# A change to a kernel

A Trainium2 kernel in raw Bass. Each change is traced through the code before it is run; then its result is given, and at the end why.

## The inputs

From the reference program:

~~~python
D_MODEL = 1024
BATCH = 1
SEQ = 512
DEPTH = 2
GRID_W = 64
CTX_LEN = 256
HEAD_DIM = 128
N_HEADS = D_MODEL // HEAD_DIM
N_KV_HEADS = N_HEADS // 4
Q_GROUP = N_HEADS // N_KV_HEADS
Q_BLOCK = 128
ATTN_SCALE = HEAD_DIM ** -0.5
ROPE_THETA = 10000.0
ROPE_PAIRS = HEAD_DIM // 4
CONV_WIDTH = 31
CONV_CH = D_MODEL
POOL_WINDOWS = (2, 4, 8, 16)
POOL_GROUPS = len(POOL_WINDOWS)
POOL_CH = D_MODEL
POOL_GROUP_CH = POOL_CH // POOL_GROUPS
N_BRANCH = 3
D_FF = 2816
FFN_CONV_WIDTH = 3
N_MOD = 6
ATTN_W = N_HEADS * HEAD_DIM
KV_W = N_KV_HEADS * HEAD_DIM
Q_END = ATTN_W
K_END = Q_END + KV_W
V_END = K_END + KV_W
CONV_END = V_END + 2 * CONV_CH
POOL_END = CONV_END + POOL_CH
D_IN = POOL_END + N_BRANCH * D_MODEL
DEEPNORM_ALPHA = (2 * DEPTH) ** 0.25
DEEPNORM_BETA = (8 * DEPTH) ** -0.25
LN_EPS = 1e-5
RMS_EPS = 1e-6
PLE_DIM = 256
EPS = 1e-6
MLA_HEADS = 4
MLA_Q_RANK = 384
MLA_KV_RANK = 256
MLA_NOPE = 128
MLA_ROPE = 64
MLA_V = 128
MLA_WIDTH = MLA_HEADS * MLA_V
GLA_HEADS = 4
def setup_inputs(seed=0):
    out = dict(first_inputs(seed))
    for name, value in second_inputs(seed + 1).items():
        if name != "x":
            out[name + "_2"] = value
    return out
def setup_inputs(seed=0):
    import zlib
    import numpy as np
    out = dict(_drawn_inputs(seed))
    spreads = {}
    factors = {'ctx': 8.0,
     'c_ctx': 5.424,
     'b_ada': 4.355,
     'b_in': 8.0,
     'q_gain': 8.0,
     'k_gain': 8.0,
     'conv_dw_b': 8.0,
     'conv_ln_g': 8.0,
     'conv_ln_b': 8.0,
     'conv_pw_b': 8.0,
     'pool_scale': 6.181,
     'b_out': 7.228,
     'ffn_dw_b': 8.0,
     'ln_mix_2': 2.744,
     'mla_q_norm_2': 8.0,
     'mla_kv_norm_2': 8.0,
     'gla_b_gate_fwd_2': 3.775,
     'gla_b_gate_bwd_2': 3.639,
     'gla_out_norm_2': 5.497,
     'ple_norm_2': 200.0,
     'final_norm_2': 21.588}
    for name, (base, spread) in spreads.items():
        noise = np.random.default_rng([zlib.crc32(name.encode()), seed]).standard_normal(out[name].shape)
        drawn = base * np.exp(spread * noise) if base else spread * noise
        out[name] = jnp.asarray(drawn.astype(out[name].dtype))
    for name, factor in factors.items():
        out[name] = (out[name] * factor).astype(out[name].dtype)
    return out
~~~

## The kernel

This version passes the check below. Parts that the changes do not touch are left out, as marked.

~~~python
import concourse.bass as bass
from concourse import mybir
from contextlib import ExitStack, contextmanager
P = 128
D = 1024
CH = D // P
SEQ, CTX = 512, 256
TOK = SEQ + CTX
LAYERS = 2
HEADS, KV_HEADS, GROUP = 8, 2, 4
TAPS = 31
PAD = TAPS // 2
# ... lines 13 to 19 left out
ATTN_SCALE = float(P) ** -0.5
LN_EPS, RMS_EPS = 1e-5, 1e-6
UNIT = 8 * P
SLOTS = 4
MLA_HEADS, MLA_ROPE = 4, 64
MLA_SCALE = float(128 + MLA_ROPE) ** -0.5
Q_CH, KV_CH = 3, 2
GLA_HEADS, GLA_PAIRS, GLA_C = 4, 2, 64
GLA_CHUNKS = SEQ // GLA_C
GLA_TAU = 16.0
IN2_UNITS = 19
UQ_ENDS = (1, 3, 5, 9, 13)
U_CQ, U_CKV, U_KR, U_LR, U_GQ, U_GK, U_GA, U_GG = 0, 3, 5, 6, 7, 9, 11, 15
# ... lines 33 to 44 left out
B_Q, B_K, B_V, B_CONV, B_GATE_IN, B_POOL, B_MERGE = 0, 8, 10, 12, 20, 28, 36
STAGES = []
for _l in range(LAYERS):
# ... lines 48 to 56 stand in the diff
    STAGES += [((_l, "u"), 2, (4, 4, 0, 0)), ((_l, "mix"), 0, (4, 4, 0, 0)), ((_l, "gate2"), 2, (4, 4, 0, 0)),
               ((_l, "gate1"), 2, (4, 4, 0, 0)), ((_l, "pw"), 2, (4, 4, 0, 0)), ((_l, "out"), 2, (4, 4, 0, 0)),
               ((_l, "ln1"), 0, (0, 0, 1, 1))]
    for _p, _n in enumerate(FF_PARTS):
        STAGES += [((_l, f"up{_p}"), _n // 2, (_n, _n, 0, 0)), ((_l, f"down{_p}"), 2, (4, 4, 0, 0))]
    STAGES += [((_l, "ln2"), 0, (0, 0, 1, 1))]
# ... lines 63 to 76 stand in the diff
for _key, _rounds, _uses in STAGES:
    RING[_key], USE[_key] = _r, list(_u)
# ... lines 79 to 88 left out
def at(buf, start, n):
    return buf[:, start:start + n] if isinstance(start, int) else buf[:, bass.ds(start, n)]
def two_blocks(nc, weights, ada_w, pool_w, vec1_d, vec2_d, gla_w_d, x_d, cond_d, ple_d, pos_d, consts_d, rope_d,
               masks_d, x_mid, out):
    f32, f32r, i32 = mybir.dt.float32, mybir.dt.float32r, mybir.dt.int32
    ALU, ACT, AX = mybir.AluOpType, mybir.ActivationFunctionType, mybir.AxisListType
    ctx = ExitStack()
    with ctx:
# ... lines 97 to 100 left out
        X = sb("x", CH * TOK)
        XH = sb("act_hi", CH * TOK, f32r)
        XL = sb("act_lo", CH * TOK, f32r)
# ... lines 104 to 107 left out
        TMP = sb("tmp", 2 * TOK)
# ... lines 109 to 112 left out
        MOD = sb("mod", LAYERS * N_MOD * CH * 2)
# ... lines 114 to 116 left out
        IDENT, PERM, ONES = sb("ident", P), sb("perm", P), sb("ones", P)
        RC = sb("inv_counts", 4 * 16)
        INVF = sb("inv_freq", 1)
        SMALL = sb("small", 48)
# ... lines 121 to 124 left out
        with nc.sbuf_tensor("arena", [P, ARENA_N], f32) as AR:
# ... lines 126 to 128 left out
        PS = ctx.enter_context(nc.psum_tensor("ps", [P, SLOTS * 1024], f32))
        ADA_PS = 3 * 1024 + 512
# ... lines 131 to 142 stand in the diff
        QN, KN, VV, PT2, DIAG2, R1, R2 = M0, M0 + 2048, M0 + 4096, M0 + 6144, M0 + 8192, M0 + 8448, M0 + 8960
        RIN2 = KN
        GF, GQI, GKI, GQX, GKS, GKT, GST, GAM = (M0, M0 + 1024, M0 + 2048, M0 + 3072, M0 + 4096, M0 + 5120,
                                                 M0 + 6144, M0 + 8192)
        SG2 = M0
        loaded = sem("params_loaded")
        tables_loaded = sem("second_block_params_loaded")
        raw_landed = [sem("raw_landed0"), sem("raw_landed1")]
        ada_landed = [sem(f"ada_landed{s}") for s in range(ADA_SLOTS)]
        units_split = sem("units_split")
        units_used = sem("units_used")
        tile_free = [sem(f"tile_free{s}") for s in range(SLOTS)]
        hi_done = sem("gpsimd_hi_done")
        paced = [sem("scalar_paced"), sem("gpsimd_paced")]
        stored = sem("output_stored")
# ... lines 158 to 169 stand in the diff
                              nm + "_out": 8})
        for d in "01":
            per_layer.update({"gate_mm" + d: 2, "soft" + d: 6, "logs" + d: 2, "exp" + d: 4, "k_state" + d: 2, "kt_mm" + d: 2,
                              "upd_mm" + d: 2, "states" + d: 1, "gla_in" + d: 5, "a_mm" + d: 4, "o_mm" + d: 4})
        def on(l, name):
            if (l // LAYERS, name) not in named:
                named[l // LAYERS, name] = sem(f"block{l // LAYERS}_{name}")
            return named[l // LAYERS, name]
        def at_least(l, name, n):
            return on(l, name), n + per_layer[name] if l % LAYERS else n
        def v1(l, name, i=0, n=1):
            return at(VEC1T, l * N_VEC1 + VEC1[name] + i, n)
# ... lines 182 to 190 left out
        def taken(l, st, t, k):
            return k + USE[l, st][t] + 1
        def emptied(l, st, t, k):
# ... lines 194 to 199 stand in the diff
        @block.sync
        def _(sp):
            for dst, src in ((VEC1T, vec1_d), (COND, cond_d), (X, x_d), (IDENT, consts_d[0]), (PERM, consts_d[1]),
                             (ONES, consts_d[2])):
# ... lines 204 to 210 stand in the diff
                sp.dma_start(RAW[:, (s % 2) * UNIT:(s % 2 + 1) * UNIT],
                             weights[bass.ds(r * SLOTS + s, 1)].rearrange("o p n -> p (o n)")).then_inc(raw_landed[s % 2], 16)
            def unit_loads(r0, r1):
                with sp.Fori(r0, r1) as r:
# ... lines 215 to 226 stand in the diff
            sp.dma_start(VEC2T[:, :], vec2_d).then_inc(tables_loaded, 16)
            sp.dma_start(GLA_W[:, :], gla_w_d).then_inc(tables_loaded, 16)
            sp.dma_start(MASK[:, :], masks_d).then_inc(tables_loaded, 16)
# ... lines 230 to 236 stand in the diff
                    for s in range(SLOTS):
# ... lines 238 to 244 stand in the diff
            sp.wait_ge(*at_least(2 * LAYERS, "y", CH))
            sp.dma_start(out, X[:, :].rearrange("p (c t) -> p c t", c=CH)[:, :, 0:SEQ]).then_inc(stored, 16)
            sp.wait_ge(stored, 16)
            sp.wait_ge(*at_least(0, "x_saved", 16))
        @block.gpsimd
        def _(pool):
            ones = CST[:, 2:3].to_broadcast([P, UNIT])
            pool.wait_ge(*at_least(0, "consts", 1))
            def split_unit(r, s):
                raw, w = RAW[:, (s % 2) * UNIT:(s % 2 + 1) * UNIT], slice(s * UNIT, (s + 1) * UNIT)
                pool.wait_ge(raw_landed[s % 2], r * 32 + (16 * (s // 2) + 16))
                pool.sem_inc(paced[1], 1)
# ... lines 257 to 266 left out
        def _(pe):
# ... lines 268 to 289 left out
            def layer_norm_sums(l, nm, sp_, ready, credit):
                pe.wait_ge(tile_free[2], taken(l, nm, 2, 0))
                for c in range(CH):
                    pe.wait_ge(*at_least(l, ready, credit + c + 1))
                    last = channel_sum(2, X[:, c * TOK:(c + 1) * TOK], sp_, c == 0, c == CH - 1)
                last.then_inc(on(l, nm + "_mean"), 1)
                square_sums(l, nm, sp_, 3)
            def square_sums(l, nm, sp_, slot, n=CH):
                pe.sem_inc(on(l, nm + "_sq_used"), 2)
                pe.wait_ge(tile_free[slot], taken(l, nm, slot, 0))
                for c in range(n):
# ... lines 301 to 337 stand in the diff
                def after(i, s):
                    for q in range(n):
                        a = first + s * n + q
                        pe.wait_ge(ada_landed[a % ADA_SLOTS], i * (SLOTS * n // ADA_SLOTS * 16) + (a // ADA_SLOTS + 1) * 16)
                        ada_unit(i * (2 * SLOTS * n) + 2 * a, a % ADA_SLOTS)
                return after
            def head_norm(l, st, c, s, k_use, sp2):
# ... lines 345 to 347 left out
                pe.wait_ge(tile_free[2], taken(l, st, 2, k))
                channel_sum(2, TMP[:, (s % 2) * TOK:(s % 2 + 1) * TOK], sp2, True, True).then_inc(on(l, "norm_ms"), 1)
# ... lines 350 to 352 left out
            def block1(l):
# ... lines 354 to 378 left out
                    pe.wait_ge(tile_free[s], taken(l, "kv", s, 0))
# ... lines 380 to 383 left out
                for t in range(TOK // P):
                    if t % 4 == 0:
                        pe.wait_ge(tile_free[t // 4], taken(l, "kv", t // 4, 1))
                    for n, (w, act) in enumerate(((WH, XH), (WH, XL), (WL, XH))):
                        for k in range(CH):
                            slot = 2 + k // 4
                            last = nc.tensor.matmul(PS[:, t * 256:(t + 1) * 256],
                                                    act[:, k * TOK + t * P:k * TOK + (t + 1) * P],
                                                    w[:, slot * UNIT + (k % 4) * 256:slot * UNIT + (k % 4 + 1) * 256],
                                                    start=(n == 0 and k == 0), stop=(n == 2 and k == CH - 1))
                    if t == 3:
                        last.then_inc(on(l, "v_mm"), 1)
                        head_norm(l, "kv", HEADS + 1, 1, 0, BOTH)
                last.then_inc(units_used, 2)
# ... lines 398 to 420 stand in the diff
                layer_norm_sums(l, "cln", sp_, "conv_out", 0)
                if l == 0:
                    pe.wait_ge(tile_free[3], taken(0, "ada_rest", 3, 0))
                linear(l, "u", 2, sp_, after=after.get("u"))
                pe.wait_ge(*at_least(l, "pool_w", 16))
                for g in range(4):
                    pe.wait_ge(*at_least(l, "pooled", 2 * g + 2))
                    for o in range(2):
                        pe.wait_ge(tile_free[o], taken(l, "mix", o, g))
# ... lines 430 to 447 left out
            def block2(l):
# ... lines 449 to 499 left out
                for n, c in enumerate((0, 1, U_KR)):
                    pe.wait_ge(tile_free[n % 2], emptied(l, "uq", n, 2) if n < 2 else emptied(l, "in", c % 2, c // 2))
                    pe.wait_ge(tile_free[n], taken(l, "rope", n, 0))
# ... lines 503 to 520 stand in the diff
                every = slice(0, P)
                for d in range(2):
                    for p in range(GLA_PAIRS):
                        pe.wait_ge(tile_free[p], taken(l, f"gla_gate{d}", p, 0))
                        g0 = (l - LAYERS) * 256 + p * P
                        nc.tensor.matmul(ps(p, 0, SEQ), GLA_W[32 * d:32 * d + 16, g0:g0 + P],
                                         AR[32 * d:32 * d + 16, U + U_LR * SEQ:U + (U_LR + 1) * SEQ], start=True, stop=True)\
                            .then_inc(on(l, f"gate_mm{d}"), 1)
                    for p in range(GLA_PAIRS):
                        pe.wait_ge(*at_least(l, f"k_state{d}", p + 1))
                        pe.wait_ge(tile_free[p], taken(l, f"gla_kt{d}", p, 0))
# ... lines 532 to 536 left out
                    for p in range(GLA_PAIRS):
                        pe.wait_ge(tile_free[p], taken(l, f"gla_upd{d}", p, 0))
                        for n in range(GLA_CHUNKS):
                            t, rows = n // 2, slice(64 * (n % 2), 64 * (n % 2) + 64)
                            for e in range(2):
                                k0 = GKT + p * SEQ + t * P + 64 * e
# ... lines 543 to 617 left out
        def _(act):
            def tmp(u, n):
                return TMP[:, u * TOK:u * TOK + n]
# ... lines 621 to 646 left out
            def layer_norm_squares(l, nm, W):
                squares(l, nm, W, lambda i, s: act.wait_ge(*at_least(l, nm + "_centered", i * SLOTS + s + 1)), 3, 1.0 / D, EPS[0], LN_R)
# ... lines 649 to 654 left out
            def evacuate(l, st, rounds, dst, func, bias, before=None):
                W = width(l)
                with act.Fori(0, rounds) as i:
                    for s in range(SLOTS):
# ... lines 659 to 661 left out
                        act.sem_inc(paced[0], 1)
                        nc.scalar.activation(dst(i, s, W), ps(s % 2, 0, W), func, bias=v1(l, "b_in", i * SLOTS + (bias + s)))\
                            .then_inc(tile_free[s % 2], 1)
            def scaled_residual(l, st, gate, bias, dst, done, first):
                with act.Fori(0, 2) as i:
                    for s in range(SLOTS):
                        act.wait_ge(units_used, unit_done(l, st, i, s))
                        act.wait_ge(*at_least(l, done, i * SLOTS + (first + s + 1)))
                        act.sem_inc(paced[0], 1)
                        for j, (a, b) in enumerate(spans(l)):
                            last = nc.scalar.activation(AR[:, dst + s * TOK + a:dst + s * TOK + b], ps(s % 2, a, b), ACT.Identity,
# ... lines 673 to 685 stand in the diff
                    act.wait_ge(on(0, "mod"), 1)
                    with act.Fori(0, CH // 2) as i:
                        for u in range(2):
                            act.wait_ge(*at_least(l, "h_lo", i * 2 + u + 1))
                            act.sem_inc(paced[0], 1)
                            for dst, c0 in ((tmp(u, TOK), None), (XH, (i * 2 + u) * TOK)):
                                for j, (a, b) in enumerate(BOTH):
                                    last = nc.scalar.activation(dst[:, a:b] if c0 is None else at(dst, c0 + a, b - a),
                                                                at(X, (i * 2 + u) * TOK + a, b - a), ACT.Identity,
                                                                bias=at(MOD, i * 4 + mod(0, 0, u, j), 1),
                                                                scale=at(MOD, i * 4 + mod(0, 1, u, j), 1))
# ... lines 697 to 703 left out
                    nc.scalar.activation(tmp(t, w), ps(t, 0, w), ACT.Square, bias=v1(l, "b_in", c)).then_inc(on(l, "norm_sq"), 1)
# ... lines 705 to 727 left out
                with act.Fori(0, 4) as i:
                    for u in range(2):
                        act.wait_ge(units_used, unit_done(l, "conv", i, 2 * u))
                        act.sem_inc(paced[0], 1)
                        nc.scalar.activation(at(X, (i * 2 + u) * TOK, W), ps(0, 0, W), ACT.Identity,
                                             bias=v1(l, "b_in", i * 2 + (B_CONV + u))).then_inc(tile_free[0], 1)
                        act.wait_ge(units_used, unit_done(l, "conv", i, 2 * u + 1))
                        act.sem_inc(paced[0], 1)
                        nc.scalar.activation(at(AR, B0 + (i * 2 + u) * TOK, W), ps(1, 0, W), ACT.Sigmoid,
# ... lines 737 to 764 stand in the diff
                    act.wait_ge(*at_least(l, "mixed", 2 * (c // 2) + 2))
                    nc.scalar.activation(AR[:, B0 + c * TOK:B0 + c * TOK + W], ps(c % 2, 0, W), ACT.Copy,
                                         scale=v1(l, "pool_scale", c)).then_inc(tile_free[c % 2], 1)
                evacuate(l, "gate2", 2, lambda i, s, w: AR[:, SG + s * TOK:SG + s * TOK + w], ACT.Sigmoid, B_MERGE + 2 * CH,
                         lambda i, s: act.wait_ge(*at_least(l, "sg_free", i * SLOTS + s + 1)))
                with act.Fori(0, CH) as c:
                    act.wait_ge(*at_least(l, "cln_scaled", c + 1))
                    x = at(X, c * TOK, W)
                    act.sem_inc(paced[0], 1)
                    nc.scalar.activation(x, x, ACT.Silu, bias=v1(l, "cln_b", c)).then_inc(on(l, "cact"), 1)
# ... lines 775 to 815 left out
            def block2(l):
# ... lines 817 to 855 left out
                for j in range(14):
# ... lines 857 to 859 left out
                    else:
                        act.wait_ge(*at_least(l, "uq_mm", sum(m not in UQ_ENDS for m in range(j + 1))))
# ... lines 862 to 869 stand in the diff
                    def gate(g, p):
                        return AR[:, g + p * SEQ:g + (p + 1) * SEQ]
                    for p in both:
                        act.wait_ge(*at_least(l, f"gate_mm{d}", p + 1))
                        nc.scalar.activation(gate(GQI, p), ps(p, 0, SEQ), ACT.Abs, bias=v2(l - LAYERS, bias, p)).then_inc(on(l, f"soft{d}"), 1)
                    act.wait_ge(*at_least(l, f"soft{d}", 2))
                    for p in both:
                        nc.scalar.activation(gate(GQI, p), gate(GQI, p), ACT.Exp, scale=-1.0).then_inc(on(l, f"soft{d}"), 1)
                    act.wait_ge(*at_least(l, f"soft{d}", 4))
                    for p in both:
                        nc.scalar.activation(gate(GQI, p), gate(GQI, p), ACT.Ln, bias=CST[:, 2:3]).then_inc(on(l, f"soft{d}"), 1)
                    for p in both:
# ... lines 882 to 887 left out
                        nc.scalar.activation(SMALL[:, 24 + 8 * p:32 + 8 * p], SMALL[:, 8 + 8 * p:16 + 8 * p], ACT.Exp,
                                             scale=1.0 / GLA_TAU).then_inc(on(l, f"exp{d}"), 1)
# ... lines 890 to 923 left out
        def _(dve):
            V = nc.vector
            def tmp(u, n):
                return TMP[:, u * TOK:u * TOK + n]
            def split(hi, lo, src):
                V.tensor_copy(hi, src)
                dve.drain()
                return V.tensor_tensor(lo, src, hi.bitcast(f32), ALU.subtract)
# ... lines 932 to 985 left out
            def modulation(l, m0, m1):
                n = (m1 - m0) * CH
                a = mod(l, m0, 0, 0)
                V.tensor_tensor(streams(MOD, a, 2 * n), streams(PS, ADA_PS + a, 2 * n),
                                v1(l, "b_ada", m0 * CH, n).unsqueeze(2).to_broadcast([P, n, 2]), ALU.add)
# ... lines 991 to 994 left out
                        V.tensor_scalar(MOD[:, a:a + 2 * CH], MOD[:, a:a + 2 * CH], 1.0, None, ALU.add)
# ... lines 996 to 1029 stand in the diff
                V.memset(AR[:, PADB:PADB + TW], 0.0)
                dve.drain()
                with dve.Fori(0, CH // 2) as i:
                    for u in range(2):
                        c = i * 2 + u
                        dve.wait_ge(tile_free[0], emptied(l, "conv", 0, c))
                        dve.wait_ge(tile_free[1], emptied(l, "conv", 1, c))
# ... lines 1037 to 1039 left out
                        last.then_inc(on(l, "glu"), 1)
# ... lines 1041 to 1093 left out
            def block1(l):
# ... lines 1095 to 1100 left out
                V.tensor_scalar(BG[:, 0:HEADS], v1(l, "b_in", B_Q, HEADS), v1(l, "q_gain"), None, ALU.mult)
                V.tensor_scalar(BG[:, HEADS:HEADS + KV_HEADS], v1(l, "b_in", B_K, KV_HEADS), v1(l, "k_gain"), None, ALU.mult)
                dve.drain().then_inc(on(l, "qk_bias"), 1)
                dve.sem_inc(on(l, "h_lo"), 2)
                dve.sem_inc(on(l, "norm_done"), 2)
# ... lines 1106 to 1111 left out
                def head_norm(st, c, s, k, src, w):
                    q, t1, t2 = (at(AR, a, SEQ) for a in (src, T1 + (s % 2) * SEQ, T2 + (s % 2) * SEQ))
# ... lines 1114 to 1125 left out
                    V.tensor_tensor(q, t1, AR[:, r0:r0 + SEQ], ALU.mult).then_inc(on(l, "norm_done"), 1)
                with dve.Fori(0, 2) as i:
                    for s in range(SLOTS):
                        head_norm("q", i * SLOTS + s, s, i * SLOTS + s, (i * SLOTS + s) * TOK + Q0, W)
# ... lines 1130 to 1145 stand in the diff
                inverse_root(l, "cln", W)
                scale(l, "cln", "cln_g", W)
                pool_windows(l, W)
                with dve.Fori(0, 2) as i:
                    for s in range(SLOTS):
                        q, b = at(AR, Q0 + (i * SLOTS + s) * TOK, W), at(AR, B0 + (i * SLOTS + s) * TOK, W)
                        dve.wait_ge(tile_free[s % 2], emptied(l, "gate2", s % 2, use(i, s)))
# ... lines 1153 to 1262 left out
            def block2(l):
# ... lines 1264 to 1284 left out
                t1, t2 = AR[:, R1:R1 + SEQ], AR[:, R2:R2 + SEQ]
                for n, c in enumerate((0, 1, U_KR)):
                    x = AR[:, U + c * SEQ:U + (c + 1) * SEQ]
                    dve.wait_ge(*at_least(l, "rope_sw", n + 1))
                    dve.drain()
                    V.tensor_tensor(t1, x, AR[:, COS2:COS2 + SEQ], ALU.mult)
                    V.tensor_tensor(t2, ps(n, 0, SEQ), AR[:, SIN2:SIN2 + SEQ], ALU.mult).then_inc(tile_free[n], 1)
# ... lines 1292 to 1304 stand in the diff
                def u_(c):
                    return AR[:, U + c * SEQ:U + (c + 1) * SEQ]
                def chunks(a):
                    return a.rearrange("p (n c) -> p n c", c=GLA_C)
                starts = TMP[:, 0:SEQ]
# ... lines 1310 to 1313 left out
                for d in range(2):
                    bias = "b_gate_f" if d == 0 else "b_gate_b"
# ... lines 1316 to 1363 left out
                    for t in range(4):
# ... lines 1365 to 1367 left out
                        for e in range(2):
                            dst = AR[:, GAM + (t % 2) * 512:GAM + (t % 2 + 1) * 512].rearrange("p (a e i) -> p a e i", a=2, e=2)[:, :, e, :]
                            last = V.copy_predicated(dst, MASK[:, d * P:(d + 1) * P].unsqueeze(1).to_broadcast([P, 2, P]),
                                                     ps(t % 2, e * 512, e * 512 + 256).rearrange("p (a i) -> p a i", a=2))
                        last.then_inc(tile_free[t % 2], 1)
                dve.wait_ge(tile_free[1], emptied(l, "gla_ms", 1, 0))
                V.reciprocal(AR[:, GQX:GQX + 4 * SEQ], AR[:, GQX:GQX + 4 * SEQ])
                for h in range(GLA_HEADS):
                    dve.drain()
                    i_ = V.scalar_tensor_tensor(t1, PS[:, 2048 + h * 512:2048 + (h + 1) * 512], v2(l - LAYERS, "out_norm"),
# ... lines 1378 to 1384 left out
                    split(XH[:, c0:c0 + SEQ], XL[:, c0:c0 + SEQ], t1).then_inc(on(l, "y_lo"), 1)
# ... lines 1386 to 1458 left out
        kv = [_packed(np, ukv[:, :, :P].reshape(KV_CH * P, -1)), _rows(np, ukv[:, :, P:].reshape(KV_CH * P, -1))]
# ... lines 1460 to 1487 left out
    ada_w = np.concatenate([_units(np, a["w_ada"][l]) for l in range(LAYERS)])
# ... lines 1489 to 1521 left out
~~~

## The check

Each version is built for the chip and then run in the instruction-level simulator with its race detector on. The run must end, and the outputs must be finite and agree with the reference within bounds. A version can fail by a data race, a semaphore race, a deadlock, NaN or inf, wrong values, a read of memory that it has not written, or a refusal by the build. The simulator fills memory that was never written with NaN and refuses most reads of bytes that still belong to an earlier tile.

## Change 1, to the kernel above

~~~diff
--- before.py
+++ after.py
@@ -48,9 +48,9 @@
     if _l == 0:
         STAGES += [((_l, "ada"), 0, (0, 0, 0, 1))]
     STAGES += [((_l, "q"), 2, (4, 4, 8, 8)), ((_l, "kv"), 1, (2, 2, 2, 2)), ((_l, "conv"), 4, (8, 8, 0, 0)),
-               ((_l, "gate0"), 2, (4, 4, 0, 0)), ((_l, "attn"), 0, (24, 16, 16, 16))]
+               ((_l, "gate0"), 2, (4, 4, 0, 0)), ((_l, "attn"), 0, (16, 16, 32, 16))]
     if _l == 0:
-        STAGES += [((_l, "attn_ctx"), 0, (16, 8, 8, 8))]
+        STAGES += [((_l, "attn_ctx"), 0, (8, 8, 16, 8))]
     STAGES += [((_l, "cln"), 0, (0, 0, 1, 1))]
     if _l == 0:
         STAGES += [((_l, "ada_rest"), 0, (0, 0, 0, 1))]
@@ -63,14 +63,14 @@
 for _l in range(LAYERS, 2 * LAYERS):
     STAGES += [((_l, "rms1"), 0, (0, 0, 1, 0)), ((_l, "in"), 5, (10, 9, 0, 0)), ((_l, "rmsq"), 0, (1, 1, 0, 0)),
                ((_l, "gv"), 1, (0, 0, 1, 1)), ((_l, "uq"), 2, (7, 7, 0, 0)), ((_l, "rope"), 0, (1, 1, 1, 0)),
-               ((_l, "mla"), 0, (12, 8, 8, 8))]
+               ((_l, "mla"), 0, (8, 8, 16, 8))]
     for _d in range(2):
         STAGES += [((_l, f"gla_gate{_d}"), 0, (1, 1, 0, 0)), ((_l, f"gla_kt{_d}"), 0, (1, 1, 0, 0)),
                    ((_l, f"gla_upd{_d}"), 0, (1, 1, 0, 0)), ((_l, f"gla_a{_d}"), 0, (2, 2, 0, 0))]
     STAGES += [((_l, "gla_o"), 0, (0, 0, 1, 1)), ((_l, "gla_ms"), 0, (1, 1, 0, 0)), ((_l, "w_out"), 2, (4, 4, 0, 0)),
                ((_l, "rms2"), 0, (0, 0, 1, 0)), ((_l, "pg"), 2, (4, 4, 0, 0)), ((_l, "pp"), 1, (4, 4, 0, 0))]
 STAGES += [((2 * LAYERS, "rms"), 0, (0, 0, 1, 0))]
-ADA_FIRST, ADA_SLOTS = 2 * CH, 2
+ADA_FIRST, ADA_SLOTS = 2 * CH, 4
 ADA_LATER = (("u", 3), ("gate2", 3), ("gate1", 3), ("pw", 1))
 RING, USE = {}, {}
 _r, _u = 0, [0] * SLOTS
@@ -131,12 +131,14 @@
         def ps(s, a=0, b=None):
             return PS[:, s * 1024 + a:s * 1024 + b]
         Q0, B0, K0, V0, SCR = 0, CH * TOK, 2 * CH * TOK, 2 * CH * TOK + 2 * TOK, 2 * CH * TOK + 2 * TOK + 1536
-        ADA0 = K0
-        LN_R = V0 + 512
+        def ada_slot(s, k=0, n=UNIT):
+            a = s * UNIT + k
+            return AR[:, K0 + a:K0 + a + n] if s < 3 else TMP[:, k:k + n]
+        LN_R = SCR
         RIN, T1, T2, COS, SIN = SCR, SCR + 1536, SCR + 2560, SCR + 3584, SCR + 4096
         PADB, ACC0, ACC1 = SCR, SCR + TW, SCR + 2 * TW
         POOLW = SCR + 3 * TW
-        QS, PT, DIAG = SCR, SCR + 1536, SCR + 4608
+        PT, DIAG = SCR, SCR + 4608
         SG, PWT = SCR, SCR
         APAD, CV, GT, FT = 2 * CH * TOK, 2 * CH * TOK + 1544, 2 * CH * TOK + 3088, 2 * CH * TOK + 4624
         U, COS2, SIN2, M0 = 0, IN2_UNITS * SEQ, IN2_UNITS * SEQ + SEQ, IN2_UNITS * SEQ + 2 * SEQ
@@ -158,12 +160,12 @@
         named = {}
         per_layer = dict(
             qk_bias=1, h_t=0, h_hi=8, h_lo=10, rope_table=16, norm_sq=10, norm_ms=12, swapped=10, norm_done=12, v_mm=1,
-            glu=8, taps=CH * TAPS, conv_out=8, attn_q=8, attn_s=32, attn_max=32, attn_diag=32, attn_t=34, attn_o=9,
+            glu=8, taps=CH * TAPS, conv_out=8, attn_s=32, attn_max=32, attn_diag=32, attn_t=32, attn_o=16,
             pool_w=16, q_gated=8, pooled=8, mixed=8, sg_free=20 - 8, merged=8, cact=8, cact_hi=8, cact_lo=8, x_back=16,
             m=8, m_hi=8, m_lo=8, res1=12, res2=28, apad=1, h2_t=8, h2_hi=8, h2_lo=8, ff_conv=FF_CH, ff_silu=FF_CH,
             g_split=FF_CH,
             u_t=8, u_hi=8, u_lo=8, rmsq_sq=5, rmsq_sq_used=7, c_t=5, c_hi=5, c_lo=5, uq_mm=9, rope_sw=3, roped=3, mla_s=16, mla_max=16,
-            mla_diag=16, mla_t=18, mla_o=5, o_sq=4, o_ms=4, y_lo=8, u2_t=8, u2_hi=8, u2_lo=8, p_raw=16,
+            mla_diag=16, mla_t=16, mla_o=8, o_sq=4, o_ms=4, y_lo=8, u2_t=8, u2_hi=8, u2_lo=8, p_raw=16,
             p_split=2, pp_mm=6, h_out=8)
         for nm in ("cln", "ln1", "ln2", "rms1", "rms2"):
             per_layer.update({nm + "_mean": 1, nm + "_centered": 8, nm + "_sq": 8, nm + "_sq_used": 10, nm + "_scaled": 8,
@@ -194,6 +196,12 @@
             return k + USE[l, st][t] + 2
         def use(i, s):
             return i * 2 + s // 2
+        def diagonal(st, it):
+            a = (DIAG2 if st == "mla" else DIAG) + (it % 2) * P
+            return AR[:, a:a + P]
+        def turned(st, m, k, nk):
+            a = (PT2 if st == "mla" else PT) + ((m % 2) * nk + k) * 2 * P
+            return AR[:, a:a + 2 * P]
         def mod(l, m, c, j):
             return c * 2 + ((l * N_MOD + m) * CH * 2 + j)
         block = ctx.enter_context(nc.Block())
@@ -204,7 +212,7 @@
                 sp.dma_start(dst[:, :], src).then_inc(loaded, 16)
             sp.dma_start(RC[:, :], consts_d[3][:, 0:64]).then_inc(loaded, 16)
             def ada_load(n, slot):
-                sp.dma_start(at(AR, ADA0 + slot * UNIT, UNIT), ada_w[bass.ds(n, 1)].rearrange("o p n -> p (o n)"))\
+                sp.dma_start(ada_slot(slot), ada_w[bass.ds(n, 1)].rearrange("o p n -> p (o n)"))\
                   .then_inc(ada_landed[slot], 16)
             def unit_load(r, s):
                 sp.wait_ge(units_split, r * SLOTS + s - 1)
@@ -215,12 +223,12 @@
                     for s in range(SLOTS):
                         unit_load(r, s)
             for s in range(ADA_SLOTS):
-                sp.dma_start(at(AR, ADA0 + s * UNIT, UNIT), ada_w[s]).then_inc(ada_landed[s], 16)
+                sp.dma_start(ada_slot(s), ada_w[s]).then_inc(ada_landed[s], 16)
             for s in range(2):
                 sp.dma_start(RAW[:, s * UNIT:(s + 1) * UNIT], weights[s]).then_inc(raw_landed[s], 16)
             with sp.Fori(1, ADA_FIRST // ADA_SLOTS) as r:
                 for s in range(ADA_SLOTS):
-                    sp.wait_ge(on(0, "ada_used"), r * ADA_SLOTS + s - 1)
+                    sp.wait_ge(on(0, "ada_used"), r * ADA_SLOTS + (s - ADA_SLOTS + 1))
                     ada_load(r * ADA_SLOTS + s, s)
             for s in range(2, SLOTS):
                 unit_load(0, s)
@@ -230,7 +238,7 @@
             with nc.allow_non_contiguous_dma(reason="one value for each partition"):
                 sp.dma_start(INVF[:, :], consts_d[3][:, 64:65]).then_inc(tables_loaded, 16)
             unit_loads(1, RING[0, "u"] + 1)
-            sp.wait_ge(*at_least(0, "cln_mean", 1))
+            sp.wait_ge(*at_least(0, "cln_sq_used", CH + 2))
             first = ADA_FIRST
             for st, n in ADA_LATER:
                 with sp.Fori(0, 2) as r:
@@ -238,7 +246,7 @@
                         unit_load(r + (RING[0, st] + 1), s)
                         for q in range(n):
                             a = first + s * n + q
-                            sp.wait_ge(on(0, "ada_used"), r * (SLOTS * n) + (a - 1))
+                            sp.wait_ge(on(0, "ada_used"), r * (SLOTS * n) + (a - ADA_SLOTS + 1))
                             ada_load(r * (SLOTS * n) + a, a % ADA_SLOTS)
                 first += 2 * SLOTS * n
             unit_loads(RING[0, "out"] + 1, ROUNDS)
@@ -301,37 +309,37 @@
                     pe.wait_ge(*at_least(l, nm + "_sq", c + 1))
                     channel_sum(slot, TMP[:, (c % 2) * TOK:(c % 2 + 1) * TOK], sp_, c == 0, c == n - 1)\
                         .then_inc(on(l, nm + "_sq_used"), 1)
-            def attention(l, st, nq, keys, scores, values, pt0, diag0, hh, kw):
-                nk = len(keys)
-                even, odd = (nq + 1) // 2, nq // 2
-                def s_tile(j):
-                    pe.wait_ge(tile_free[j % 2], taken(l, st, j % 2, hh * ((even + 1) if j % 2 == 0 else odd) + j // 2))
-                    scores(j).then_inc(on(l, st + "_s"), 1)
-                def t_tile(j):
-                    pe.wait_ge(tile_free[j % 2], emptied(l, st, j % 2, hh * ((even + 1) if j % 2 == 0 else odd) + j // 2))
-                    pe.wait_ge(*at_least(l, st + "_diag", hh * nq + j + 1))
-                    pe.wait_ge(tile_free[2 + j % 2], taken(l, st, 2 + j % 2, hh * (even if j % 2 == 0 else odd) + j // 2))
-                    for n in range(nk):
-                        last = nc.tensor.matmul(ps(2 + j % 2, n * P, (n + 1) * P),
-                                                TMP[:, (j % 2) * TOK + n * P:(j % 2) * TOK + (n + 1) * P],
-                                                AR[:, diag0 + (j % 2) * P:diag0 + (j % 2 + 1) * P], start=True, stop=True)
+            def attention(l, st, n, nk, scores, values):
+                def s_tile(it):
+                    pe.wait_ge(tile_free[it % 2], taken(l, st, it % 2, it // 2))
+                    scores(it).then_inc(on(l, st + "_s"), 1)
+                def t_tile(it):
+                    pe.wait_ge(*at_least(l, st + "_diag", it + 1))
+                    pe.wait_ge(tile_free[2], taken(l, st, 2, it))
+                    for k in range(nk):
+                        last = nc.tensor.matmul(ps(2, k * P, (k + 1) * P), TMP[:, (it % 2) * TOK + k * P:(it % 2) * TOK + (k + 1) * P],
+                                                diagonal(st, it), start=True, stop=True)
                     last.then_inc(on(l, st + "_t"), 1)
+                def pair(m):
+                    pe.wait_ge(tile_free[2], emptied(l, st, 2, 2 * m + 1))
+                    pe.wait_ge(tile_free[3], taken(l, st, 3, max(m - 1, 0)))
+                    for k in range(nk):
+                        last = nc.tensor.matmul(ps(3, (m % 2) * 512, (m % 2) * 512 + 2 * P), values(m, k), turned(st, m, k, nk),
+                                                start=(k == 0), stop=(k == nk - 1))
+                    last.then_inc(on(l, st + "_o"), 1)
                 s_tile(0)
-                for j in range(1, nq):
-                    s_tile(j)
-                    t_tile(j - 1)
-                t_tile(nq - 1)
-                pe.wait_ge(tile_free[2], emptied(l, st, 2, hh * even + even - 1))
-                pe.wait_ge(tile_free[3], emptied(l, st, 3, hh * odd + odd - 1))
-                pe.wait_ge(tile_free[0], taken(l, st, 0, hh * (even + 1) + even))
-                for n, kt in enumerate(keys):
-                    last = nc.tensor.matmul(ps(0, 0, nq * P), values(kt), AR[:, pt0 + n * kw:pt0 + n * kw + nq * P],
-                                            start=(n == 0), stop=(n == nk - 1))
-                last.then_inc(on(l, st + "_o"), 1)
+                s_tile(1)
+                for it in range(n):
+                    t_tile(it)
+                    if it + 2 < n:
+                        s_tile(it + 2)
+                    if it % 2 == 0 and it:
+                        pair(it // 2 - 1)
+                pair(n // 2 - 1)
             def ada_unit(col, slot):
                 for k in range(CH):
                     last = nc.tensor.matmul(at(PS, col + ADA_PS, 2),
-                                            AR[:, ADA0 + slot * UNIT + k * P:ADA0 + slot * UNIT + (k + 1) * P],
+                                            ada_slot(slot, k * P, P),
                                             COND[:, 2 * k:2 * k + 2], start=(k == 0), stop=(k == CH - 1))
                 last.then_inc(on(0, "ada_used"), 1)
             def ada_units(first, n):
@@ -398,23 +406,19 @@
                 linear(l, "conv", 4, sp_)
                 linear(l, "gate0", 2, sp_)
                 def heads(st, q0, nq, keys):
-                    pe.sem_inc(on(l, st + "_t"), 2)
-                    pe.sem_inc(on(l, st + "_o"), 1)
-                    for kv in range(KV_HEADS):
-                        with pe.Fori(0, 2) as i:
-                            for u in range(2):
-                                hh = i * 2 + (4 * kv + u)
-                                pe.wait_ge(*at_least(l, st + "_q", hh + 1))
-                                def scores(j):
-                                    k0, k1 = keys[0] * P, (keys[-1] + 1) * P
-                                    for a in range(k0, k1, 512):
-                                        b = min(a + 512, k1)
-                                        last = nc.tensor.matmul(ps(j % 2, a - k0, b - k0),
-                                                                AR[:, QS + u * TOK + j * P:QS + u * TOK + (j + 1) * P],
-                                                                AR[:, K0 + kv * TOK + a:K0 + kv * TOK + b], start=True, stop=True)
-                                    return last
-                                attention(l, st, nq, keys, scores,
-                                          lambda t: AR[:, V0 + t * 256 + kv * P:V0 + t * 256 + (kv + 1) * P], PT, DIAG, hh, SEQ)
+                    nk, k0 = len(keys), keys[0] * P
+                    def scores(it):
+                        hh, j = it // nq, it % nq
+                        q, k = Q0 + hh * TOK + q0 + j * P, K0 + hh // GROUP * TOK + k0
+                        for a in range(0, nk * P, 512):
+                            b = min(a + 512, nk * P)
+                            last = nc.tensor.matmul(ps(it % 2, a, b), AR[:, q:q + P], AR[:, k + a:k + b], start=True, stop=True)
+                        return last
+                    def values(m, k):
+                        v = V0 + keys[k] * 256 + 2 * m // nq // GROUP * P
+                        return AR[:, v:v + P]
+                    attention(l, st, HEADS * nq, nk, scores, values)
+                pe.wait_ge(*at_least(l, "norm_done", HEADS + KV_HEADS + 2))
                 heads("attn", 0, 4, range(6))
                 if l == 0:
                     heads("attn_ctx", SEQ, 2, range(4, 6))
@@ -503,18 +507,17 @@
                     nc.tensor.matmul(ps(n, 0, SEQ), PERM[:, :], AR[:, U + c * SEQ:U + (c + 1) * SEQ], start=True, stop=True)\
                         .then_inc(on(l, "rope_sw"), 1)
                 pe.wait_ge(*at_least(l, "roped", 3))
-                pe.sem_inc(on(l, "mla_t"), 2)
-                pe.sem_inc(on(l, "mla_o"), 1)
-                for h in range(MLA_HEADS):
-                    r = 64 * (h % 2)
-                    def scores(j):
-                        nc.tensor.matmul(ps(j % 2, 0, SEQ), AR[:, QN + h * SEQ + j * P:QN + h * SEQ + (j + 1) * P],
-                                         AR[:, KN + h * SEQ:KN + (h + 1) * SEQ], start=True, stop=False)
-                        q0 = U + (h // 2) * SEQ + j * P
-                        return nc.tensor.matmul(ps(j % 2, 0, SEQ), AR[r:r + 64, q0:q0 + P],
-                                                AR[r:r + 64, U + U_KR * SEQ:U + (U_KR + 1) * SEQ], start=False, stop=True)
-                    attention(l, "mla", 4, range(4), scores, lambda t: AR[:, VV + t * SEQ + h * P:VV + t * SEQ + (h + 1) * P],
-                              PT2, DIAG2, h, SEQ)
+                def scores(it):
+                    h, j, r = it // 4, it % 4, 64 * (it // 4 % 2)
+                    nc.tensor.matmul(ps(it % 2, 0, SEQ), AR[:, QN + h * SEQ + j * P:QN + h * SEQ + (j + 1) * P],
+                                     AR[:, KN + h * SEQ:KN + (h + 1) * SEQ], start=True, stop=False)
+                    q0 = U + (h // 2) * SEQ + j * P
+                    return nc.tensor.matmul(ps(it % 2, 0, SEQ), AR[r:r + 64, q0:q0 + P],
+                                            AR[r:r + 64, U + U_KR * SEQ:U + (U_KR + 1) * SEQ], start=False, stop=True)
+                def values(m, k):
+                    v = VV + k * SEQ + m // 2 * P
+                    return AR[:, v:v + P]
+                attention(l, "mla", 4 * MLA_HEADS, 4, scores, values)
                 def gv(rows, t, h):
                     c = (2 * t + h // 2) * TOK + SEQ + (h % 2) * P
                     return X[rows, c:c + P]
@@ -673,13 +676,19 @@
                                                         bias=at(GB, i * 8 + (l * CH * 2 + 2 * s + j), 1) if bias else 0.0,
                                                         scale=at(MOD, i * 8 + mod(l, gate, s, j), 1))
                         last.then_inc(tile_free[s % 2], 1)
-            def probabilities(l, st, nq, nk, scale, hh):
-                even, odd = (nq + 1) // 2, nq // 2
-                for j in range(nq):
-                    act.wait_ge(*at_least(l, st + "_max", hh * nq + j + 1))
-                    act.wait_ge(*at_least(l, st + "_t", hh * nq + j + 1))
-                    nc.scalar.activation(tmp(j % 2, nk * P), ps(j % 2, 0, nk * P), ACT.Exp, bias=SMALL[:, j % 2:j % 2 + 1],
-                                         scale=scale, accum_out=SMALL[:, 2 + j % 2:3 + j % 2]).then_inc(tile_free[j % 2], 1)
+            def attention(l, st, n, nk, scale, copy_out):
+                for it in range(n):
+                    act.wait_ge(*at_least(l, st + "_max", it + 1))
+                    if it >= 2:
+                        act.wait_ge(*at_least(l, st + "_t", it - 1))
+                    nc.scalar.activation(tmp(it % 2, nk * P), ps(it % 2, 0, nk * P), ACT.Exp, bias=SMALL[:, it % 2:it % 2 + 1],
+                                         scale=scale, accum_out=SMALL[:, 2 + it % 2:3 + it % 2]).then_inc(tile_free[it % 2], 1)
+                    if it % 2 and it >= 3:
+                        out_of(l, st, it // 2 - 1, copy_out)
+                out_of(l, st, n // 2 - 1, copy_out)
+            def out_of(l, st, m, copy_out):
+                act.wait_ge(*at_least(l, st + "_o", m + 1))
+                copy_out(m, ps(3, (m % 2) * 512, (m % 2) * 512 + 2 * P)).then_inc(tile_free[3], 1)
             def block1(l):
                 W = width(l)
                 if l == 0:
@@ -737,28 +746,18 @@
                                              bias=v1(l, "b_in", i * 2 + (B_GATE_IN + u))).then_inc(tile_free[1], 1)
                 evacuate(l, "gate0", 2, lambda i, s, w: at(AR, B0 + (i * SLOTS + s) * TOK, w), ACT.Sigmoid, B_MERGE,
                          lambda i, s: act.wait_ge(*at_least(l, "glu", i * SLOTS + s + 1)))
-                act.wait_ge(*at_least(l, "norm_done", HEADS + KV_HEADS + 2))
-                act.wait_ge(*at_least(l, "conv_out", CH))
                 def heads(st, q0, nq, nk):
-                    even = (nq + 1) // 2
-                    for kv in range(KV_HEADS):
-                        with act.Fori(0, 2) as i:
-                            for u in range(2):
-                                hh = i * 2 + (4 * kv + u)
-                                q = at(AR, Q0 + q0 + hh * TOK, nq * P)
-                                act.sem_inc(paced[0], 1)
-                                nc.scalar.activation(AR[:, QS + u * TOK:QS + u * TOK + nq * P], q, ACT.Copy)\
-                                    .then_inc(on(l, st + "_q"), 1)
-                                probabilities(l, st, nq, nk, ATTN_SCALE, hh)
-                                act.wait_ge(*at_least(l, st + "_o", hh + 2))
-                                act.sem_inc(paced[0], 1)
-                                nc.scalar.activation(q, ps(0, 0, nq * P), ACT.Identity, bias=v1(l, "b_in", B_V + kv))\
-                                    .then_inc(tile_free[0], 1)
+                    def copy_out(m, o):
+                        hh = 2 * m // nq
+                        a = Q0 + hh * TOK + q0 + 2 * m % nq * P
+                        return nc.scalar.activation(AR[:, a:a + 2 * P], o, ACT.Identity, bias=v1(l, "b_in", B_V + hh // GROUP))
+                    attention(l, st, HEADS * nq, nk, ATTN_SCALE, copy_out)
                 heads("attn", 0, 4, 6)
                 if l == 0:
                     heads("attn_ctx", SEQ, 2, 2)
+                layer_norm_squares(l, "cln", W)
+                act.wait_ge(*at_least(l, "cln_scaled", CH))
                 act.dma_start(AR[:, POOLW:POOLW + 2048], pool_w[l]).then_inc(on(l, "pool_w"), 16)
-                layer_norm_squares(l, "cln", W)
                 evacuate(l, "u", 2, lambda i, s, w: at(AR, B0 + (i * SLOTS + s) * TOK, w), ACT.Identity, B_POOL,
                          lambda i, s: act.wait_ge(*at_least(l, "q_gated", i * SLOTS + s + 1)))
                 for c in range(CH):
@@ -862,8 +861,8 @@
                     a = (QN + j * SEQ if j < 4 else U + (j - 4) * SEQ if j < 6 else KN + (j - 6) * SEQ if j < 10
                          else VV + (j - 10) * SEQ)
                     nc.scalar.activation(AR[:, a:a + SEQ], ps(j % 2, 0, SEQ), ACT.Copy).then_inc(tile_free[j % 2], 1)
-                for h in range(MLA_HEADS):
-                    probabilities(l, "mla", 4, 4, MLA_SCALE, h)
+                attention(l, "mla", 4 * MLA_HEADS, 4, MLA_SCALE,
+                          lambda m, o: nc.scalar.activation(AR[:, QN + m * 2 * P:QN + (m + 1) * 2 * P], o, ACT.Copy))
                 for d in range(2):
                     bias = "b_gate_f" if d == 0 else "b_gate_b"
                     both = range(GLA_PAIRS)
@@ -996,34 +995,28 @@
                 if m0 <= 2 < m1:
                     V.tensor_tensor(streams(GB, l * 2 * CH, 2 * CH), streams(MOD, mod(l, 2, 0, 0), 2 * CH),
                                     v1(l, "b_out", 0, CH).unsqueeze(2).to_broadcast([P, CH, 2]), ALU.mult)
-            def attention(l, st, nq, nk, scale, pt0, diag0, hh):
-                even, odd = (nq + 1) // 2, nq // 2
-                def use(j):
-                    return hh * ((even + 1) if j % 2 == 0 else odd) + j // 2
-                def maximum(j):
-                    dve.wait_ge(*at_least(l, st + "_s", hh * nq + j + 1))
-                    V.tensor_reduce(SMALL[:, 4 + j % 2:5 + j % 2], ps(j % 2, 0, nk * P), AX.X, ALU.max)
-                    dve.drain()
-                    V.tensor_scalar(SMALL[:, j % 2:j % 2 + 1], SMALL[:, 4 + j % 2:5 + j % 2], -scale, None, ALU.mult)\
+            def attention(l, st, n, nk, scale):
+                def maximum(it):
+                    dve.wait_ge(*at_least(l, st + "_s", it + 1))
+                    V.tensor_reduce(SMALL[:, 4 + it % 2:5 + it % 2], ps(it % 2, 0, nk * P), AX.X, ALU.max)
+                    dve.drain()
+                    V.tensor_scalar(SMALL[:, it % 2:it % 2 + 1], SMALL[:, 4 + it % 2:5 + it % 2], -scale, None, ALU.mult)\
                         .then_inc(on(l, st + "_max"), 1)
-                def diagonal(j):
-                    dve.wait_ge(tile_free[j % 2], emptied(l, st, j % 2, use(j)))
-                    V.reciprocal(SMALL[:, 6 + j % 2:7 + j % 2], SMALL[:, 2 + j % 2:3 + j % 2])
-                    dve.drain()
-                    V.tensor_scalar(AR[:, diag0 + (j % 2) * P:diag0 + (j % 2 + 1) * P], IDENT[:, :], SMALL[:, 6 + j % 2:7 + j % 2],
-                                    None, ALU.mult).then_inc(on(l, st + "_diag"), 1)
-                def turned(j):
-                    dve.wait_ge(*at_least(l, st + "_t", hh * nq + j + 3))
-                    V.tensor_copy(AR[:, pt0:pt0 + nk * SEQ].rearrange("p (k q) -> p k q", k=nk)[:, :, j * P:(j + 1) * P],
-                                  ps(2 + j % 2, 0, nk * P).rearrange("p (k q) -> p k q", k=nk)).then_inc(tile_free[2 + j % 2], 1)
-                dve.wait_ge(*at_least(l, st + "_o", hh + 1))
                 maximum(0)
-                for j in range(1, nq):
-                    maximum(j)
-                    diagonal(j - 1)
-                    turned(j - 1)
-                diagonal(nq - 1)
-                turned(nq - 1)
+                for it in range(n):
+                    if it + 1 < n:
+                        maximum(it + 1)
+                    dve.wait_ge(tile_free[it % 2], emptied(l, st, it % 2, it // 2))
+                    V.reciprocal(SMALL[:, 6 + it % 2:7 + it % 2], SMALL[:, 2 + it % 2:3 + it % 2])
+                    dve.drain()
+                    V.tensor_scalar(diagonal(st, it), IDENT[:, :], SMALL[:, 6 + it % 2:7 + it % 2], None, ALU.mult)\
+                        .then_inc(on(l, st + "_diag"), 1)
+                    dve.wait_ge(*at_least(l, st + "_t", it + 1))
+                    if it >= 4:
+                        dve.wait_ge(*at_least(l, st + "_o", it // 2 - 1))
+                    whole = (PT2 if st == "mla" else PT) + (it // 2 % 2) * nk * 2 * P
+                    V.tensor_copy(AR[:, whole:whole + nk * 2 * P].rearrange("p (k q) -> p k q", k=nk)[:, :, it % 2 * P:(it % 2 + 1) * P],
+                                  ps(2, 0, nk * P).rearrange("p (k q) -> p k q", k=nk)).then_inc(tile_free[2], 1)
             def convolve(l, W):
                 n = W + (PAD if l == 0 else 0)
                 dve.drain()
@@ -1130,16 +1123,11 @@
                 for s in range(KV_HEADS):
                     head_norm("kv", HEADS + s, s, s, K0 + s * TOK, TOK)
                 convolve(l, W)
-                def heads(st, nq, nk):
-                    for kv in range(KV_HEADS):
-                        with dve.Fori(0, 2) as i:
-                            for u in range(2):
-                                attention(l, st, nq, nk, ATTN_SCALE, PT, DIAG, i * 2 + (4 * kv + u))
-                heads("attn", 4, 6)
+                attention(l, "attn", 4 * HEADS, 6, ATTN_SCALE)
                 if l == 0:
-                    heads("attn_ctx", 2, 2)
+                    attention(l, "attn_ctx", 2 * HEADS, 2, ATTN_SCALE)
                 center(l, "cln", W)
-                dve.wait_ge(tile_free[0], emptied(l, "attn_ctx", 0, 15) if l == 0 else emptied(l, "attn", 0, 23))
+                dve.wait_ge(tile_free[3], emptied(l, "attn_ctx", 3, HEADS - 1) if l == 0 else emptied(l, "attn", 3, 2 * HEADS - 1))
                 with dve.Fori(0, CH) as c:
                     q = at(AR, c * TOK + Q0, W)
                     V.tensor_tensor(q, q, at(AR, c * TOK + B0, W), ALU.mult).then_inc(on(l, "q_gated"), 1)
@@ -1292,13 +1280,13 @@
                     dve.drain()
                     V.tensor_tensor(x, t1, t2, ALU.add).then_inc(on(l, "roped"), 1)
                 dve.drain()
+                attention(l, "mla", 4 * MLA_HEADS, 4, MLA_SCALE)
                 for h in range(MLA_HEADS):
-                    attention(l, "mla", 4, 4, MLA_SCALE, PT2, DIAG2, h)
-                    dve.wait_ge(*at_least(l, "mla_o", h + 2))
-                    V.tensor_tensor(t1, ps(0, 0, SEQ), AR[:, U + (U_GA + h) * SEQ:U + (U_GA + h + 1) * SEQ], ALU.mult)\
-                        .then_inc(tile_free[0], 1)
-                    dve.drain()
-                    split(XH[:, h * TOK:h * TOK + SEQ], XL[:, h * TOK:h * TOK + SEQ], t1).then_inc(on(l, "y_lo"), 1)
+                    q = AR[:, QN + h * SEQ:QN + (h + 1) * SEQ]
+                    dve.wait_ge(tile_free[3], emptied(l, "mla", 3, 2 * h + 1))
+                    V.tensor_tensor(q, q, AR[:, U + (U_GA + h) * SEQ:U + (U_GA + h + 1) * SEQ], ALU.mult)
+                    dve.drain()
+                    split(XH[:, h * TOK:h * TOK + SEQ], XL[:, h * TOK:h * TOK + SEQ], q).then_inc(on(l, "y_lo"), 1)
                 both = range(GLA_PAIRS)
                 def gate(g, p):
                     return AR[:, g + p * SEQ:g + (p + 1) * SEQ]
~~~

### Trace

1. The hunks, in order.
- STAGES: attn (16,16,32,16), attn_ctx (8,8,16,8), mla (8,8,16,8); ADA_SLOTS becomes 4.
- Arena: ADA slots 0-2 at K0, slot 3 in TMP; LN_R moves to SCR; QS goes, PT becomes SCR.
- per_layer: attn_q dropped; attn_t 32, attn_o 16, mla_t 16, mla_o 8.
- New helpers `diagonal` and `turned`.
- SP: ada loads and their waits; the later loads wait for cln_sq_used.
- PE: one flat attention loop with `pair` into ps(3); scores and values for attn and mla.
- ACT: flat attention, `out_of`; block 1 copy_out to Q0, POOLW load later; block 2 copy_out to QN.
- DVE: flat attention; the q_gated wait; mla gating in place in QN.

2. Tile counts. For n=32, `s_tile` uses tiles 0 and 1 16 times each, `t_tile` uses tile 2 32 times, `pair` uses tile 3 16 times: (16,16,32,16). For n=16: (8,8,16,8). The semaphore totals match: t 32/16, o 16/8. These agree.

3. ADA slots. K0=12288 and SCR=K0+1536+1536=K0+3072, so slots 0-2 end exactly at SCR; slot 3 takes 1024 of TMP's 1536 words. Is a slot refilled too soon? The load of unit r*4+s waits for `ada_used` of r*4+s-3, which is the count once unit r*4+s-4 has been consumed. For r=1, s=0 that is 1; for r=3, s=3 it is 12. The later loads use a-3, the same rule. PE's landing wait adds i*n*16 to (a//4+1)*16, with 4n loads a round over 4 slots. The later loads start after cln_sq_used 10 = 2+8, so PE has read the cln squares in TMP and, earlier, K and V. Any other TMP users in u to pw would stand in omitted lines. The printed lines close it.

4. PE against ACT and DVE in attention. PE issues s0, s1, t0, s2, t1, s3, t2, s4, pair0, and so on to t31, pair15.
- TMP: exp(it) waits for `_t` at it-1, so t_tile(it-2) has read that half. For it=2 this is 1, for it=31 it is 30.
- PT: the copy at it=4 waits for `_o` at 1, which is pair 0; at it=31 for 14, which is pair 13. Regions alternate by m%2.
- diagonal: the write at it+2 follows DVE's own wait for `_t` it+1.
- ps(3): pair m waits m-1+USE+1, so pair m-2 is emptied; halves of 512 fp32 are whole banks, so ACT reading one and PE writing the other differ by bank, as the Trainium skill's PSUM page asks.

5. Can the three queues block each other? ACT at odd it runs exp(it), then out_of(it//2-1). At it=3 this waits for pair0, issued after t2 and s4; t2 needs diag 2, hence exp2, already done. s4 needs exp2 emptied. DVE's maximum(4) needs s4, which precedes pair0. At it=31, out_of(14) waits for pair14, issued at PE trip 30; then pair15 needs turned 31. No cycle appears.

6. Block 1 data. PE now waits for norm_done 12 itself, covering Q and K. Is V, written by ACT, ordered before PE reads it? pair follows diag, diag follows exp's tile_free, and exp follows the V evacuation on ACT. Closed. The dropped conv_out wait guarded ACT's QS writes, which are gone. copy_out for m=5, nq=4 gives hh=2 and offset 256; those queries' scores are finished before `_o`. The q_gated wait is for pair 7 of attn_ctx or pair 15 of attn. Closed.

7. LN_R at SCR. PT there is read by PE before the cln sums that lead to ACT's squares. POOLW at SCR+3*TW may overlap PT, but its load now waits for cln_scaled 8, behind all of that. DVE's scale reads precede its pool_windows. In block 2 SCR is M0+4608, in VV; rmsq is consumed before VV is evacuated at j=10. Where the ple rows land stands in omitted lines.

8. Block 2 gating. copy_out puts pair m at QN+m*256; head h is pairs 2h and 2h+1, so the layout holds. DVE waits for tile_free[3] of pair 2h+1, then runs `V.tensor_tensor(q, q, ...)` and `split(..., q)`, where q = QN+h*512. QN = M0, so heads 2 and 3 occupy M0+1024 to M0+2048. Does anything else write there? GQI = M0+1024 and `gate(GQI, p)` covers M0+1024+p*512, p=0,1: exactly heads 2 and 3.

9. Who orders ACT's GQI writes after DVE's QN accesses? After out_of(7), ACT runs the d=0 gates: `act.wait_ge(*at_least(l, "gate_mm0", p + 1))`, then Abs into gate(GQI, p). PE issues those gate matmuls straight after `attention(...)`, with only the definition of gv and `every` between. Their wait is `taken(l, "gla_gate0", p, 0)` on tile_free[0] or [1], whose last mla increments come from ACT's exp. U_LR and GLA_W carry no wait on y_lo. So nothing in this chain depends on DVE having gated heads 2 and 3.

10. Could earlier waits imply it? ACT's last wait on DVE's work is mla_max 16, signalled by maximum(15) before diag 15. pair7 needs turned(15), DVE's last copy, which also precedes the gating loop. After that copy DVE must still run a multiply, two drains, a copy and a subtract for each head, four times. Meanwhile PE runs pair7 and two gate matmuls, ACT copies out pair 7 and overwrites QN head 2 with Abs values, then head 3. The removed DVE code read ps(0) into t1 = R1 = M0+8448, outside GQI; QN was then read by PE only, whose gate matmuls came later in its queue. Engines synchronise only through semaphores, by the architecture page of the Trainium skill, so ACT's writes and DVE's reads and writes of heads 2 and 3 are unordered.

11. Ranking. The collision recurs in layers 2 and 3 and is missing its order on every schedule. Overwritten head values would also be wrong, but a race detector would meet the unordered pair first. No deadlock or build fault was found in the printed lines. The forecast is a data race over M0+1024 to M0+2048.

Verdict before the run: it fails with a data race (chance of passing: 4 in 100).

### Result

The version failed with a data race.

~~~text
RaceCondition: Single-core race (core 0)
WRITE(arena) without proper synchronization with prior op WRITE(arena) which is DVE instruction #2070, but this WRITE is only synchronized with DVE instructions through #2063.
Prior Instruction I-21383 : DVE TensorTensor wait:S[tile_free3]>=76 out=[dt.float32@arena_set+11776:[[20224, 128], [1, 512]]] in=[dt.float32@arena_set+11776:[[20224, 128], [1, 512]], dt.float32@arena_set+6656:[[20224, 128], [1, 512]]] op=AluOpType.mult 
Current Instruction I-15162 : ACT Activation wait:S[block1_gate_mm0]>=1 out=[dt.float32@arena_set+11776:[[20224, 128], [1, 512]]] in=[dt.float32@ps_set:[[4096, 128], [1, 512]], dt.float32@vec2_set+13:[[60, 128], [1, 1]], 1, 0] func=ActivationFunctionType.Abs  update:S[block1_soft0]++1
~~~

## Trying a fix

Steps 8 to 10 found it: DVE #2070 (I-21383) is head 2's multiply at arena+11776, which is M0+1024, and ACT's I-15162 is the first Abs into GQI, waiting only on `gate_mm0`. ACT must wait for all four heads' `y_lo` increments.

~~~diff
--- before.py
+++ after.py
@@ -864,4 +864,5 @@
                 attention(l, "mla", 4 * MLA_HEADS, 4, MLA_SCALE,
                           lambda m, o: nc.scalar.activation(AR[:, QN + m * 2 * P:QN + (m + 1) * 2 * P], o, ACT.Copy))
+                act.wait_ge(*at_least(l, "y_lo", MLA_HEADS))
                 for d in range(2):
                     bias = "b_gate_f" if d == 0 else "b_gate_b"
~~~

Each head's `y_lo` increment sits on the subtract, the last access to q, so a count of 4 covers heads 2 and 3. DVE needs only ACT's copies of pairs 0 to 7, already issued, so no cycle arises. Four MLA heads and likely four GLA heads make up `y_lo=8`, giving 12 in layer 3. The remaining risk is a later fault in left-out lines, which the early stop hid. Chance of passing: 80 in 100.

The patched version passed the check.

The run confirms that the count of 4 closes the race and that no other fault shows in the simulator; the patched version was not run on a chip. The patch cures the fault and keeps the change whole. It gives up the overlap of ACT's first gate activations with DVE's gating. The first Abs, over head 2, needs only a count of 3; the second, over head 3, needs the count of 4. A separate buffer would also serve.

## Why change 1 failed

The rule is the one on the Trainium skill's architecture page: engines run in parallel and synchronize only through semaphores, so a buffer that one engine reuses needs a wait that covers the other engine's last access.

Before the change PE was the last reader of QN, and ACT's waits on the gate matmuls, later in PE's queue, covered it.

A chip can meet this fault (not run): ACT may overwrite heads 2 and 3 before DVE gates them.

The trace in hindsight. The forecast of the trace was right. Steps 8 to 10 decided it, and they hold: two names cover the same bytes, and ACT's order reaches DVE only as far as its copies of the transposed tiles.

The V evacuation on ACT in step 6, any other TMP users in step 3 and the rmsq and LN_R readers in step 7 rested on left-out lines. The pass settles those doubts for the simulator, since the patched version leaves these places alone. The trace named no second fault, and none showed.

To carry over. When a result is redirected into a buffer that other names alias, add up the offsets of every alias and check that each engine writing one next waits, directly or through a chain, on the new last reader or writer.
